# A change to a kernel

A Trainium2 kernel in raw Bass. Each change is traced through the code before it is run; then its result is given, and at the end why.

## The inputs

From the reference program:

~~~python
D_MODEL = 1024
BATCH = 1
SEQ = 512
DEPTH = 2
MIX_WIDTH = D_MODEL
A_HEADS = 4
A_HEAD_DIM = MIX_WIDTH // 2 // A_HEADS
A_WIDTH = A_HEADS * A_HEAD_DIM
B_HEADS = 4
B_HEAD_DIM = MIX_WIDTH // 2 // B_HEADS
B_WIDTH = B_HEADS * B_HEAD_DIM
IN_AB = A_WIDTH + 2 * B_WIDTH
CONV_WIDTH = 31
POOL_WINDOWS = (2, 4, 8, 16)
C_GROUPS = len(POOL_WINDOWS)
C_GROUP_DIM = D_MODEL // C_GROUPS
D_FF = int(math.ceil((8 * D_MODEL / 3) / 256) * 256)
N_EVEN = (DEPTH + 1) // 2
N_ODD = DEPTH // 2
RMS_EPS = 1e-6
LN_EPS = 1e-5
GRID_W = 64
CTX_LEN = 256
N_MIXERS = 2
BLOCK = 128
WINDOW = 128
HEAD_DIM = 64
A_HEADS_2 = D_MODEL // HEAD_DIM
A_KV_HEADS = max(1, A_HEADS_2 // 8)
B_HEADS_2 = D_MODEL // (2 * HEAD_DIM)
D_FF_2 = 4 * D_MODEL
N_MOD = 6
ROPE_BASE = 10000.0
SUBLN_EPS = 1e-5
NEG_INF = -1e30
DEEPNORM_ALPHA = (2 * DEPTH) ** 0.25
DEEPNORM_BETA = (8 * DEPTH) ** -0.25
N_A_LAYERS = (DEPTH + 1) // 2
N_B_LAYERS = DEPTH // 2
_drawn_inputs = setup_inputs
def setup_inputs(seed=0):
    out = dict(first_inputs(seed))
    for name, value in second_inputs(seed + 1).items():
        if name != "x":
            out[name + "_2"] = value
    return out
def setup_inputs(seed=0):
    import zlib
    import numpy as np
    out = dict(_drawn_inputs(seed))
    spreads = {}
    factors = {'conv_b': 3.7,
     'conv_ln_b': 7.282,
     'ctx_2': 3.409,
     'b_ada_2': 3.13,
     'a_wq_2': 5.403,
     'a_wk_2': 5.316,
     'a_sink_2': 8.0,
     'b_lq1_2': 64.0,
     'b_lk1_2': 64.0,
     'b_lq2_2': 8.0,
     'b_lk2_2': 64.0,
     'b_subln_g_2': 8.0}
    for name, (base, spread) in spreads.items():
        noise = np.random.default_rng([zlib.crc32(name.encode()), seed]).standard_normal(out[name].shape)
        drawn = base * np.exp(spread * noise) if base else spread * noise
        out[name] = __import__('jax').numpy.asarray(drawn.astype(out[name].dtype))
    for name, factor in factors.items():
        out[name] = (out[name] * factor).astype(out[name].dtype)
    return out
~~~

## The kernel

This version passes the check below. Parts that the changes do not touch are left out, as marked.

~~~python
import math
from contextlib import ExitStack
import numpy as np
import concourse.bass as bass
import concourse.mybir as mybir
F32 = mybir.dt.float32
F32R = mybir.dt.float32r
BF16 = mybir.dt.bfloat16
ALU = mybir.AluOpType
ACT = mybir.ActivationFunctionType
AX_X = mybir.AxisListType.X
P = 128
D = 1024
KT = D // P
T = 512
C = 256
TT = T + C
BLK = 2048
HALF = BLK // 2
RING = 3
QT = T // P
NTT = TT // P
DH = 64
HEADS_A = 4
TAPS = 31
PADC = TAPS // 2
UP = T + 2 * PADC
EDGE = 8
# ... lines 29 to 45 left out
SUB_OVER = 2.0 ** 48
Q_TILES = [*range(QT, NTT), *range(QT)]
UNITS = [(g, e, n, h) for g in range(2) for e in range(2) for n in Q_TILES for h in range(4)]
N_UNITS = len(UNITS)
LEAD = 3
TAKE_AT = {first + 2 * h: (g, e, h) for first, g, e in ((15, 0, 1), (33, 1, 0), (63, 1, 1)) for h in range(4)}
KEYS_AT = 28
V_FIRST = 2
# ... lines 54 to 62 stand in the diff
B_WOUT = B_WIN + 6
FF_BLOCKS = 5 * FF_IT + 2
B_FF = [B_WOUT + 4, B_WOUT + 4 + FF_BLOCKS + 1]
B_POOL = B_FF[0] + FF_BLOCKS
B_KV = B_FF[1] + FF_BLOCKS
B_WQA = B_KV + 2
B_WOA = B_WQA + 4
ML_BLOCKS = 2 * ML_IT
# ... lines 71 to 74 left out
N_BLOCKS = B_ML1 + ML_BLOCKS
B_ML = [B_ML0, B_ML1]
def is_ada(b):
    for first in B_FF:
        at = b - first
# ... lines 80 to 86 left out
SPLITS = [0]
# ... lines 88 to 90 left out
ADA_GROUP = 32
# ... lines 92 to 101 left out
N_VEC = _n
def build(nc, ins, out):
    ctx = ExitStack()
    with ctx:
# ... lines 106 to 114 left out
        tiles = {n: KT for n in norms}
# ... lines 116 to 133 left out
        for kind, steps in (("ff", FF_IT), ("ml", ML_IT)):
            pair = (kind + "0", kind + "1")
# ... lines 136 to 147 left out
        def sem(name):
            name = shared.get(name, (name, 0))[0]
            if name not in sems:
                sems[name] = ctx.enter_context(nc.semaphore(name))
            return sems[name]
        def when(name, count):
            return sem(name), count + shared.get(name, (name, 0))[1]
        def block_used(b):
            return when("w_used", 2 * b + 2)
        def z_ready(engine, bank):
            if bank in (4, 7):
                engine.wait_ge(*when("w_used", 2 * B_POOL + (1 if bank == 4 else 2)))
            else:
                engine.wait_ge(*when("map_done", 1 if bank in (0, 2, 6) else 2 if bank in (1, 3) else 3))
        X = sb("X", [P, KT, TT])
        Ahi = sb("Ahi", [P, KT, TT], F32R)
        Ahi_at = nc.sbuf_base - 4 * KT * TT
        Alo = sb("Alo", [P, KT, TT], F32R)
        whi = sb("whi", [P, RING, BLK], F32R)
        raw = sb("raw", [P, RING, BLK])
        wlo = nc.alloc_sbuf_tensor_at("wlo", [P, RING, BLK], F32R, offset=nc.sbuf_base - 4 * RING * BLK)
        tmp = sb("tmp", [P, 4, TT])
# ... lines 170 to 173 left out
        vec = sb("vec", [P, N_VEC])
        ident = sb("ident", [P, P])
        ones = sb("ones", [P, P])
        epsr = sb("epsr", [P, 3])
# ... lines 178 to 187 left out
        ARENA = 16128
        arena = sb("arena", [P, ARENA])
        arena_at = nc.sbuf_base - 4 * ARENA
        def carve(at, *shape):
            n = int(np.prod(shape))
            assert at + n <= ARENA, (at, shape)
# ... lines 194 to 199 left out
        hhi = nc.alloc_sbuf_tensor_at("hhi", [P, 3, 2, TT], F32R, offset=arena_at)
        hlo = nc.alloc_sbuf_tensor_at("hlo", [P, 3, 2, TT], F32R, offset=arena_at + 4 * 6 * TT)
        H_END = 12 * TT
        csil, _ = carve(ARENA - KT * ADA_GROUP, KT, ADA_GROUP)
        halves, HALVES_END = carve(H_END, 2, TT)
        dft, at = carve(0, 2, QT, T)
        upad, at = carve(at, 4, UP)
        conv, at = carve(at, 4, T)
        pf, at = carve(at, 4, T)
        zz, at = carve(at, 2, QT * 256)
        csd, at = carve(at, 256)
# ... lines 211 to 216 stand in the diff
        wins, at = carve(HALVES_END, 4, BANDW)
        eye, at = carve(at, BANDW)
        assert at <= HALVES_END + 4 * T
        ending = nc.alloc_sbuf_tensor_at("ending", [P, 2, 4, 2 * P], F32R, offset=arena_at + 4 * HALVES_END)
        arow, at = carve(HALVES_END + 4 * T, 2, 256)
        band = nc.alloc_sbuf_tensor_at("band", [P, 4, BANDW], F32R, offset=arena_at + 4 * at)
        edge = nc.alloc_sbuf_tensor_at("edge", [P, 4, 2, EDGE], F32R, offset=arena_at + 4 * (at + 4 * BANDW))
        icnt, at = carve(at + 4 * BANDW + 8 * EDGE, 4, 2 * EDGE)
        assert at <= ARENA - KT * ADA_GROUP
        O, O_END = carve(0, KT, TT)
        cosq, at = carve(HALVES_END, T)
        sinq, at = carve(at, T)
        masks, base = carve(at, 2, P)
        swapA = halves[:, :, 0:T]
        vT = tmp[:, 1, :]
        kh, kl = (std_r[:, :], Alo[:, 0, :]), (rstd_r[:, :], Alo[:, 1, :])
        probA = [tmp[:, i, 0:641] for i in (2, 3, 0, 1)]
        ptA0, at = carve(O_END, 5, T)
        assert at <= H_END
        kd, at = carve(base, 2, TT)
        vA, at = carve(at, NTT, P)
# ... lines 238 to 247 left out
        aT, at = carve(O_END, NTT, T)
        assert at <= H_END
        vB, at = carve(H_END, NTT, 256)
        assert at == HALVES_END
        q0 = nc.alloc_sbuf_tensor_at("q0", [P, KT, TT], F32R, offset=arena_at)
        at = base - 2 * P
        k012 = nc.alloc_sbuf_tensor_at("k012", [P, 3, TT], F32R, offset=arena_at + 4 * at)
        q1 = nc.alloc_sbuf_tensor_at("q1", [P, KT, 256], F32R, offset=arena_at + 4 * (at + 3 * TT))
        assert at + 3 * TT + KT * 256 <= ARENA
        qB = (q0[:, :, T:TT], q1[:, :, :])
        kB = [[k012[:, 0, :], k012[:, 1, :]], [k012[:, 2, :], rstd_r[:, :]]]
        ps = ctx.enter_context(nc.psum_tensor("ps", [P, 8, 512], F32))
        psf = ps[:, :, :].rearrange("p b n -> p (b n)")
        def turn_at(u):
            return 4 * 512 if u < 7 else 0
        def window(n):
            return (max(0, n - 1), min(QT, n + 2)) if n < QT else (0, 0)
        means, roots, inv = std[:, 0:TT // 4], std[:, 192:192 + TT // 4], std[:, 384:384 + TT // 4]
        def conv_root(h):
# ... lines 267 to 272 stand in the diff
            return [*range(*window(n)), *range(QT, NTT)]
        def scores_at(u, n):
            mid = 2 * (u % 2) * 512 + 512
            return mid if len(keys(n)) == 4 else mid + C - len(keys(n)) * P
        def v(name, i, n=1):
            a = _cols[name][0] + i
            return vec[:, a:a + n]
# ... lines 280 to 283 left out
        def _(sp):
            def load_small(name, dst):
                sp.dma_start(dst, ins[name]).then_inc(sem("small"), 16)
            def load(b, slot, half):
                sp.dma_start(raw[:, slot, half * HALF:(half + 1) * HALF],
                             ins["stream"][b, :, half * HALF:(half + 1) * HALF]).then_inc(sem(f"raw{slot}{half}"), 16)
            for h in range(2):
                sp.dma_start(X[:, 4 * h:4 * h + 4, 0:T], ins["xT"][:, 4 * h:4 * h + 4, :]).then_inc(sem(f"x{h}"), 16)
            sp.dma_start(ident[:, :], ins["ident"]).then_inc(sem("unit"), 16)
            sp.dma_start(vec[:, :], ins["vec"]).then_inc(sem("vec"), 16)
            for b in range(RING):
                for half in range(2):
                    load(b, b, half)
            load_small("csd", csd)
# ... lines 298 to 304 stand in the diff
                        load(RING * i + s, s, half)
            for b in range(N_BLOCKS // RING * RING, N_BLOCKS):
                for half in range(2):
                    sp.wait_ge(*when("w_used", 2 * (b - RING) + half + 1))
                    load(b, b % RING, half)
            for h in range(2):
                sp.wait_ge(*when("l4_res", 4 * h + 4))
                sp.dma_start(out[:, 4 * h:4 * h + 4, :], X[:, 4 * h:4 * h + 4, 0:T]).then_inc(sem("stored"), 16)
            sp.wait_ge(*when("stored", 32))
        @block.gpsimd
        def _(pool):
            def split(s, half, loaded, nth):
                part = slice(half * HALF, (half + 1) * HALF)
                pool.wait_ge(*when(f"raw{s}{half}", loaded))
                pool.sem_inc(sem("w_turn"), 1)
                pool.tensor_scalar(whi[:, s, part], raw[:, s, part], 1.0, 1.0, ALU.mult, ALU.mult).then_inc(sem("w_hi"), 1)
                pool.wait_ge(*when("w_hi", nth))
                pool.tensor_tensor(wlo[:, s, part], raw[:, s, part], whi[:, s, part], ALU.subtract).then_inc(sem("w_split"), 1)
# ... lines 323 to 325 left out
            def split_run(first, end):
                a, z = -(-first // RING), end // RING
                if z - a < 2:
                    for b in range(first, end):
                        split_block(b)
                    return
                for b in range(first, a * RING):
                    split_block(b)
                with pool.Fori(0, z - a) as i:
                    for s in range(RING):
                        split_block(a * RING + s, 2 * RING * i, i)
                for b in range(z * RING, end):
                    split_block(b)
# ... lines 339 to 352 left out
            def band_matrices():
                pool.wait_ge(*when("y_done", HEADS_A))
# ... lines 355 to 360 left out
                pool.tensor_scalar(eye[:, P:2 * P], ident[:, :], 1.0, None, ALU.mult).then_inc(sem("bands"), 1)
# ... lines 362 to 370 left out
                first, last = P - 2 * EDGE, 2 * P + 2 * EDGE
                for g in range(4):
# ... lines 373 to 376 left out
                    pool.tensor_tensor(wins[:, g, first:last], src[:, first - back:last - back],
                                       src[:, first + ahead:last + ahead], ALU.add).then_inc(sem("bands"), 1)
# ... lines 379 to 381 left out
                for g in range(4):
                    pool.wait_ge(*when("bands", 34 + g + 1))
                    pool.tensor_tensor(band[:, g, :], wins[:, g, :], eye, ALU.subtract).then_inc(sem("bands"), 1)
                pool.wait_ge(*when("bands", 42))
                for side in range(2):
                    own = band[:, :, P:3 * P] if side == 0 else band[:, :, 0:2 * P]
                    e0, r0 = (0, EDGE) if side == 0 else (2 * P - EDGE, 0)
                    rest = slice(r0, r0 + 2 * P - EDGE)
# ... lines 390 to 396 stand in the diff
            split_swiglu(1)
            split_run(B_KV, ring_end(B_WOA))
            for u in range(N_UNITS):
                pool.wait_ge(*when("denA", u + 1))
                prob = probA[u % 4][:, 1:1 + len(keys(UNITS[u][2])) * P]
                pool.tensor_scalar(prob, prob, sm[:, u % 8, 2:3], 1.0, ALU.mult, ALU.mult).then_inc(sem("pA"), 1)
            def norm_residual(name, use, cols):
                width = sum(n for _, n in cols)
                pool.wait_ge(*when(f"{name}_kept", 1))
                for i in range(KT + 1):
                    if i < KT:
                        pool.tensor_tensor(X[:, i, 0:width], X[:, i, 0:width], rstd[:, 0:width], ALU.mult).then_inc(sem(f"{name}_y"), 1)
                    if i >= 1:
                        pool.wait_ge(*when(f"{name}_y", i))
                        pool.tensor_scalar(X[:, i - 1, 0:width], X[:, i - 1, 0:width], rg[:, use, i - 1:i], rb[:, use, i - 1:i], ALU.mult,
                                           ALU.add).then_inc(sem(f"{name}_res"), 1)
            split_run(ring_end(B_WOA), ring_end(B_ML0 + 2))
            norm_residual("l1", 1, X_CTX)
            split_run(ring_end(B_ML0 + 2), ring_end(B_QKV + 2))
# ... lines 416 to 420 left out
        def _(pe):
            def product(dst, cols, b, off, rhs, k, kn):
                mm = None
                for w, part in ((whi, 0), (whi, 1), (wlo, 0)):
                    for c, (c0, n) in enumerate(cols):
                        mm = pe.matmul(dst[c], w[:, b % RING, off:off + P], rhs(k, part, c0, n),
                                       start=(k == 0 and w is whi and part == 0), stop=(k == kn - 1 and w is wlo))
                return mm
            def a_rhs(k, part, c0, n):
# ... lines 430 to 432 left out
            def columns(name, blocks, cols, dsts, ready=None):
                for k in range(KT):
                    if ready:
                        pe.wait_ge(*when(ready, k + 1))
                    for n, (ws, at) in enumerate(blocks):
                        if k % 4 == 0:
                            pe.wait_ge(*when("w_split", ws + (k // 4 + 1)))
                        for j in range(2):
                            mm = product(dsts[2 * n + j], cols, at, k * 256 + j * P, a_rhs, k, KT)
                            if j == 0 and k == KT - 1:
                                mm.then_inc(sem(name), 1)
                            if j == 1 and k == 3 and n == 0:
                                mm.then_inc(sem("w_used"), 1)
                            if j == 1 and k == KT - 1:
                                mm.then_inc(sem("w_used"), 2 if n else 1)
# ... lines 448 to 461 left out
            def norm_squares(name, cols):
                for k in range(KT):
                    pe.wait_ge(*when(f"{name}_sq", k + 1))
                    quarters(SQUARES[name], cols, tmp[:, k % 4, :], k).then_inc(sem(f"{name}_sum"), 1)
# ... lines 466 to 475 left out
            def done(mm, name, ends_block):
                mm.then_inc(sem("w_used" if ends_block else name), 2 if ends_block else 1)
            def dense(name, b0, cols, ready, first_two=True):
                slots = 8 // len(cols)
                dst = [[ps[:, (j % slots) * len(cols) + c, 0:n] for c, (_, n) in enumerate(cols)] for j in range(8)]
                blocks = [(SPLITS[b0 + i], b0 + i) for i in range(4)]
                for i in ((0, 2, 3) if ready else range(4)):
# ... lines 483 to 485 left out
                    columns(f"{name}_done", blocks[i:i + 1 + both], cols, dst[2 * i:], ready if both else None)
            pe.wait_ge(*when("setup", 1))
            pe.wait_ge(*when("unit", 16))
            norm_squares("n1", X_ONLY)
            win = [(SPLITS[B_WIN + i], B_WIN + i) for i in range(6)]
            banks = [[ps[:, j, :]] for j in range(8)]
            columns("win_done", win[0:2], X_ONLY, banks[0:4], "n1_out")
            columns("win_done", win[2:3], X_ONLY, banks[4:6])
# ... lines 494 to 500 stand in the diff
                mm = pe.matmul(ps[:, 4 + c, :], csd[:, c * P:(c + 1) * P], fmap, start=True, stop=True)
            mm.then_inc(sem("csm_done"), 1)
            for h in range(HEADS_A):
# ... lines 504 to 577 stand in the diff
                    for g in range(4):
                        k = 4 * half + g
                        mm = pe.matmul(ps[ADA_GROUP * g:ADA_GROUP * (g + 1), 6 + e, 0:256], csil[:, k, :],
                                       raw[:, at % RING, k * 256:(k + 1) * 256], start=(half == 0), stop=(half == 1),
                                       skip_group_check=True)
                    mm.then_inc(sem("w_used"), 1)
            def ada_select(name, pairs):
                pe.wait_ge(*when(f"{name}_arow", 2 * pairs))
# ... lines 586 to 589 left out
            def down_job(name, i, ws, at, m, rhs, cols, slots):
                if m % 4 == 0:
                    pe.wait_ge(*when("w_split", ws + (m // 4 + 1)))
# ... lines 593 to 596 left out
                mm.then_inc(sem("w_used" if m % 4 == 3 else f"{name}_down"), 1)
            def swiglu(f, name, ready):
                B0 = B_FF[f]
                def up(i, at, more, rounds):
                    for part in range(2):
                        ada(at + 2 * part, part, rounds)
                        pe.wait_ge(*when(f"{name}_silu" if part == 0 else f"{name}_mul", 2 * i))
# ... lines 604 to 614 left out
                def step(i, at, s, more=0, rounds=0):
                    pe.wait_ge(*when(f"{name}_ada", i + 1))
                    up(i + 1, at, more, rounds)
                    down(i, at + 4, s, more)
# ... lines 619 to 640 left out
            def pool_turned():
                pe.wait_ge(*when("n3_row", 1))
                pe.matmul(ps[:, 7, 0:QT], std[:, 0:P], ident[:, 0:P:32], start=True, stop=True,
                          skip_group_check=True).then_inc(sem("n3_col"), 1)
# ... lines 645 to 675 left out
                    pool_features(1, (2,)).then_inc(sem("w_used"), 1)
# ... lines 677 to 682 left out
            pool_features(3, (3,)).then_inc(sem("w_used"), 1)
# ... lines 684 to 695 left out
            mm.then_inc(sem("w_used"), 2)
# ... lines 697 to 736 left out
            def window_values(four, part):
# ... lines 738 to 742 left out
                for t in range(len(ks)):
                    if t // 2 == part:
                        heads = ptA[four % 2][:, t, :].rearrange("p (a h q) -> p h a q", a=2, h=2)
# ... lines 746 to 753 left out
            for u in range(N_UNITS + LEAD + 3):
# ... lines 755 to 764 left out
                four, part = divmod(u - LEAD - 4, 4)
# ... lines 766 to 878 left out
        def _(act):
            def copy(dst, src, scale=1.0):
                return act.activation(dst, src, ACT.Copy, scale=scale)
# ... lines 882 to 890 left out
            def norm_std(name, width, eps):
                act.wait_ge(*when(f"{name}_sum", KT))
                act.activation(roots[:, 0:width // 4], ps[:, SQUARES[name], 0:width // 4], ACT.Sqrt, scale=1.0 / D,
                               bias=epsr[:, eps:eps + 1]).then_inc(sem(f"{name}_std"), 1)
            def split_hi(name, src, ready, each, width):
                for k in range(KT):
                    act.wait_ge(*when(ready, each * (k + 1)))
                    copy(Ahi[:, k, 0:width], src(k)).then_inc(sem(f"{name}_hi"), 1)
# ... lines 899 to 905 left out
            def split_hi_modulated(name, use, cols):
                for nth, part in enumerate(PASSES[name]):
                    for k in range(KT):
                        act.wait_ge(*when(f"{name}_m", len(part) * (nth * KT + k + 1)))
                        for c in part:
                            c0, n = cols[c]
                            mm = act.activation(Ahi[:, k, c0:c0 + n], tmp[:, k % 4, c0:c0 + n], ACT.Identity,
                                                bias=s2[:, use, k, c:c + 1])
                        mm.then_inc(sem(f"{name}_hi"), 1)
            def layernorm(name, cols, use):
                width = sum(n for _, n in cols)
                act.wait_ge(*when(f"{name}_part", 1))
                copy(means[:, 0:width // 4], ps[:, PARTS[name], 0:width // 4]).then_inc(sem(f"{name}_parts"), 1)
# ... lines 919 to 923 left out
                for k in range(KT):
                    act.wait_ge(*when(f"{name}_y", k + 1))
                    act.activation(X[:, k, 0:width], X[:, k, 0:width], ACT.Identity,
                                   bias=v("ln2_b", KT + k)).then_inc(sem(f"{name}_res"), 1)
            act.wait_ge(*when("setup", 4))
            rms("n1", "x", 0)
            act.wait_ge(*when("lam", 2))
            act.activation(lamt[:, 2:4], lamt[:, 0:2], ACT.Exp).then_inc(sem("lam"), 1)
            for t, j in enumerate((2, 3, 6, 7)):
                if j % 2:
                    act.wait_ge(*block_used(B_WIN + j // 2))
                else:
                    act.wait_ge(*when("win_done", j // 2 + 1))
                act.activation(tmp[:, t, 0:T], ps[:, j, :], ACT.Sigmoid).then_inc(sem("sig"), 1)
            act.wait_ge(*when("csm_done", 1))
            for c in range(2):
                copy(csm[:, :, c * P:(c + 1) * P], ps[:, 4 + c, :].rearrange("p (h e) -> p h e", h=HEADS_A)).then_inc(sem("csm"), 1)
            for h in range(HEADS_A):
                j = 8 + h
                if j % 2:
# ... lines 944 to 950 stand in the diff
                    act.wait_ge(*when("y_done", h - 1))
                zb = (4 + 2 * (h % 2)) * 512
# ... lines 953 to 983 stand in the diff
                    for e in range(2):
                        act.wait_ge(*block_used(b_a + gap * e))
                        copy(arow[:, e, :], ps[:, 6 + e, 0:256]).then_inc(sem(f"{name}_arow"), 1)
                def step(i, b, slot, first):
                    rows(b, 1 if first else 2)
                    for j in range(2):
                        if j:
                            act.wait_ge(*block_used(b + 2 if first else b + 1))
                        else:
                            act.wait_ge(*when(f"{name}_up", 2 * i + 1))
                        if not first:
                            act.wait_ge(*when(f"{name}_mul", 2 * i + j - 1))
                        act.activation(tmp[:, 2 + j, 0:T], ps[:, j, :], ACT.Silu).then_inc(sem(f"{name}_silu"), 1)
                    for j in range(2):
                        act.wait_ge(*when(f"{name}_mul", 2 * i + j + 1))
                        copy(hhi[:, slot, j, 0:T], tmp[:, j, 0:T]).then_inc(sem(f"{name}_hi"), 1)
                step(0, B0, 0, True)
                with act.Fori(0, FF_IT // 3) as p:
# ... lines 1002 to 1011 left out
            for k in range(KT):
                act.wait_ge(*when("ff0_dfree", 8 * FF_IT + k + 1))
                copy(Ahi[:, k, 0:T], X[:, k, 0:T], v("mix_g", KT + k)).then_inc(sem("n3_hi"), 1)
                if k >= 4:
                    act.wait_ge(*when("n3_sum", k - 3))
                act.activation(tmp[:, k % 4, 0:T], X[:, k, 0:T], ACT.Square).then_inc(sem("n3_sq"), 1)
            act.wait_ge(*when("n3_sum", KT))
            copy(std[:, 0:P], ps[:, 7, 0:P]).then_inc(sem("n3_row"), 1)
            act.wait_ge(*when("n3_col", 1))
            act.activation(sm[:, 0, 0:QT], ps[:, 7, 0:QT], ACT.Sqrt, scale=1.0 / D, bias=epsr[:, 0:1]).then_inc(sem("n3_std"), 1)
# ... lines 1022 to 1027 left out
            for name, dst in (("cosq", cosq), ("sinq", sinq), ("masks", masks.rearrange("p a k -> p (a k)"))):
                act.dma_start(dst, ins[name]).then_inc(sem("tables"), 16)
# ... lines 1030 to 1053 left out
            def take_query(g, e, h):
                half = slice(DH * (h % 2), DH * (h % 2) + DH)
# ... lines 1056 to 1110 left out
            def mlp(l, name, cols):
                B0 = B_ML[l]
                width = sum(n for _, n in cols)
                def step(i, b_u, slot, first):
                    for j in range(2):
                        if j:
                            act.wait_ge(*block_used(b_u))
                        else:
                            act.wait_ge(*when(f"{name}_up", i + 1))
                        if not first:
                            act.wait_ge(*when(f"{name}_mul", 2 * i + j - 1))
                        for c, (c0, n) in enumerate(cols):
                            mm = act.activation(tmp[:, 2 + j, c0:c0 + n], ps[:, j * len(cols) + c, 0:n], ACT.Relu)
                        mm.then_inc(sem(f"{name}_relu"), 1)
                    for j in range(2):
                        act.wait_ge(*when(f"{name}_mul", 2 * i + j + 1))
                        copy(hhi[:, slot, j, 0:width], tmp[:, j, 0:width]).then_inc(sem(f"{name}_hi"), 1)
# ... lines 1128 to 1215 left out
        def _(dve):
            def split_lo(out_sem, hi_sem, k, src, width):
                dve.wait_ge(*when(hi_sem, k + 1))
                dve.tensor_tensor(Alo[:, k, 0:width], src, Ahi[:, k, 0:width], ALU.subtract).then_inc(sem(out_sem), 1)
# ... lines 1220 to 1223 left out
            def scaled(name, k, g, dst, width=T):
# ... lines 1225 to 1246 left out
            def layernorm(name, cols, use):
                width = sum(n for _, n in cols)
                dve.wait_ge(*when(f"{name}_mu", 1))
                for k in range(KT):
                    for c, (c0, n) in enumerate(cols):
                        dve.scalar_tensor_tensor(out=X[:, k, c0:c0 + n], in0=ps[:, MEAN[name] + c, 0:n], scalar=-1.0 / D,
                                                 in1=X[:, k, c0:c0 + n], op0=ALU.mult, op1=ALU.add).then_inc(sem(f"{name}_d"), 1)
# ... lines 1254 to 1265 left out
                for k in range(KT):
                    scaled(name, k, ("ln2_g", KT), X[:, k, 0:width], width).then_inc(sem(f"{name}_y"), 1)
            dve.memset(ones[:, :], 1.0).then_inc(sem("setup"), 1)
            for i, e in enumerate((RMS_EPS, LN_EPS, LN_EPS * SUB_SCALE * SUB_SCALE)):
                dve.memset(epsr[:, i:i + 1], e).then_inc(sem("setup"), 1)
            dve.memset(upad, 0.0).then_inc(sem("upad"), 1)
            dve.memset(csil, 0.0).then_inc(sem("csil"), 1)
            dve.wait_ge(*when("vec", 16))
# ... lines 1274 to 1277 left out
            dve.tensor_reduce(lamt[:, 0:2], products, AX_X, ALU.add).then_inc(sem("lam"), 1)
            rms("n1", ("mix_g", 0))
            dve.wait_ge(*when("lam", 3))
            dve.tensor_tensor(lamt[:, 4:5], lamt[:, 2:3], lamt[:, 3:4], ALU.subtract).then_inc(sem("lam"), 1)
            dve.wait_ge(*when("lam", 4))
            dve.tensor_scalar(lamt[:, 5:6], lamt[:, 4:5], LAM_INIT, -1.0, ALU.add, ALU.mult).then_inc(sem("lam"), 1)
            dve.tensor_scalar(lamt[:, 6:7], v("subln_g", 0), 1.0 - LAM_INIT, SUB_SCALE, ALU.mult, ALU.mult).then_inc(sem("lam"), 1)
            dve.wait_ge(*when("upad", 1))
            w = _cols["conv_w"][0]
            def gated(t):
                dve.wait_ge(*when("sig", t + 1))
                dve.tensor_tensor(upad[:, t, PADC:PADC + T], ps[:, t % 2 + 4 * (t // 2), :], tmp[:, t, 0:T],
                                  ALU.mult).then_inc(sem("u"), 1)
            def taps(pair, done, tap):
# ... lines 1292 to 1309 stand in the diff
                dve.reciprocal(conv_inv(h), conv_root(h)).then_inc(sem("crstd"), 1)
# ... lines 1311 to 1336 stand in the diff
            for h in range(2, 4):
                split_lo("mix_out", "mix_hi", 4 + h, tmp[:, h, 0:T], T)
            dve.wait_ge(*when("unit", 16))
            dve.tensor_reduce(sel[:, :], ident[:, :].rearrange("p (g c) -> p c g", g=P // ADA_GROUP)[:, 0:2, :], AX_X,
                              ALU.add).then_inc(sem("sel"), 1)
            for j in range(8):
                if j % 2:
# ... lines 1344 to 1350 stand in the diff
                def mods(pair):
                    dve.wait_ge(*when(f"{name}_sel", pair + 1))
                    a = _cols["b_ada"][0] + f * 2 * N_MOD * KT
                    dve.tensor_tensor(modT[:, f, bass.ds(4 * pair, 4), :].rearrange("p k s -> p (k s)"), ps[:, 6, 0:8],
                                      vec[:, bass.ds(8 * pair + a, 8)], ALU.add).then_inc(sem(f"{name}_ada"), 1)
                def hidden(i, b_u, j, first=False):
                    if j:
# ... lines 1358 to 1361 left out
                    if not first:
                        dve.wait_ge(*when(f"{name}_h", 2 * i + j - 1))
                    dve.tensor_tensor(tmp[:, j, 0:T], ps[:, 2 + j, :], tmp[:, 2 + j, 0:T], ALU.mult).then_inc(sem(f"{name}_mul"), 1)
                def hidden_lo(i, slot, j):
                    dve.wait_ge(*when(f"{name}_hi", 2 * i + j + 1))
                    dve.tensor_tensor(hlo[:, slot, j, 0:T], tmp[:, j, 0:T], hhi[:, slot, j, 0:T],
                                      ALU.subtract).then_inc(sem(f"{name}_h"), 1)
                def add_down(i, b_d, m):
                    if m % 4 == 3:
                        dve.wait_ge(*when("w_used", 2 * b_d + (m // 4 + 1)))
# ... lines 1372 to 1374 left out
                    dve.tensor_tensor(X[:, m, 0:T], ps[:, 4 + m % 2, :], X[:, m, 0:T], ALU.add).then_inc(sem(f"{name}_dfree"), 1)
                def step(i, b, slot):
                    for j in range(2):
                        hidden(i + 1, b + 3, j)
                    mods(i + 1)
                    for m in range(KT):
                        add_down(i, b + 4, m)
                        if m < 2:
                            hidden_lo(i + 1, slot, m)
# ... lines 1384 to 1474 left out
                dve.scalar_tensor_tensor(out=X[:, k, 0:T], in0=X[:, k, 0:T], scalar=rg[:, 0, k:k + 1], in1=norm_scale("n5", 0, T),
                                         op0=ALU.mult, op1=ALU.mult).then_inc(sem("n5_res"), 1)
# ... lines 1477 to 1493 left out
            def take_query(g, e, h):
                half = slice(DH * (h % 2), DH * (h % 2) + DH)
# ... lines 1496 to 1517 left out
            for u in range(N_UNITS + LEAD + 4):
# ... lines 1519 to 1532 left out
                four, part = divmod(u - LEAD - 7, 4)
# ... lines 1534 to 1721 left out
def stream(a):
    blocks = []
    win = by_inputs(a["w_in_ab"][0])
# ... lines 1725 to 1768 left out
def kernel(**inputs):
# ... lines 1770 to 1779 left out
    ins = {n: nc.dram_tensor(f"in_{n}", x.shape, F32, kind="ExternalInput").ap() for n, x in arrays.items()}
# ... lines 1781 to 1784 left out
~~~

## The check

Each version is built for the chip and then run in the instruction-level simulator with its race detector on. The run must end, and the outputs must be finite and agree with the reference within bounds. A version can fail by a data race, a semaphore race, a deadlock, NaN or inf, wrong values, a read of memory that it has not written, or a refusal by the build. The simulator fills memory that was never written with NaN and refuses most reads of bytes that still belong to an earlier tile. The race detector takes semaphore waits and drains, with what follows from them, as order. Queue order serves between TensorE's matmuls and transposes, except in the row-tile case below; on another engine it does not order a compute instruction's write after an earlier compute instruction's read, whatever the distance. It also counts as data races, when nothing orders them, two engines on one PSUM bank and 32-partition quadrant, reads included; two matmuls from different row tiles of one tiling mode into one bank and quadrant; and two Pool instructions in which different Q7 cores both read or both write the same 16 partitions, the cores being counted from each operand's start partition. A wait on an engine's compute instruction covers its earlier compute instructions. Most reads of SBUF or PSUM bytes last written under another tensor's name are refused, padding included.

## Change 1, to the kernel above

~~~diff
--- before.py
+++ after.py
@@ -54,9 +54,16 @@
 TURNED_B = [[], [], [0], [1], [2], [3], [], [4], [5], [6, 7]]
 X_ONLY = [(0, T)]
 X_CTX = [(0, T), (T, C)]
+WOUT_BANK = (6, 7, 4, 5, 0, 1, 2, 3)
+PF_BANK = (0, 1, 6, 7)
+CONV_BANK = 2
+GATES_AT = 14
+LO_AT = {14: 0, 18: 1, 22: 2, 26: 3}
+NORM_AT = {19: "centred", 23: "inverse", 26: "scaled"}
+LAST_LO_AT = 29
 PARTS = {"l1": 0, "l2": 0, "l3": 0, "l4": 0}
 MEAN = {"l1": 2, "l2": 2, "l3": 1, "l4": 1}
-SQUARES = {"n1": 6, "n2": 0, "n4": 0, "n5": 0, "l1": 0, "l2": 0, "l3": 2, "l4": 2}
+SQUARES = {"n1": 6, "n2": 6, "n4": 0, "n5": 0, "l1": 0, "l2": 0, "l3": 2, "l4": 2}
 RSTD = {"n1": 7, "n2": 5, "n4": 5, "n5": 3, "l1": 4, "l2": 4, "l3": 4, "l4": 3}
 PASSES = {"l1": [(0, 1)], "l2": [(0,), (1,)], "l3": [(0,)], "n5": [(0, 1)]}
 B_WIN = 0
@@ -211,6 +218,10 @@
         fmap, at = carve(at, 4 * P)
         csm, at = carve(at, 4, 256)
         assert at <= ARENA - KT * ADA_GROUP
+        w9 = nc.alloc_sbuf_tensor_at("w9", [P, BLK], F32, offset=arena_at)
+        w9lo = nc.alloc_sbuf_tensor_at("w9lo", [P, BLK], F32R, offset=arena_at)
+        w9hi = nc.alloc_sbuf_tensor_at("w9hi", [P, BLK], F32R, offset=arena_at + 4 * BLK)
+        assert 2 * BLK <= 2 * QT * T
         zhi = nc.alloc_sbuf_tensor_at("zhi", [P, QT, D], F32R, offset=arena_at)
         zlo = nc.alloc_sbuf_tensor_at("zlo", [P, QT, D], F32R, offset=arena_at + 4 * QT * D)
         assert 2 * QT * D <= H_END
@@ -267,6 +278,8 @@
             return std[:, h % 2 * P:h % 2 * P + P]
         def conv_inv(h):
             return std[:, 2 * P + h % 2 * P:3 * P + h % 2 * P]
+        def norm_bank(h):
+            return 4 + h if h < 2 else h
         def norm_scale(name, c0, n):
             return psf[:, RSTD[name] * 512 + c0:RSTD[name] * 512 + c0 + n]
         def keys(n):
@@ -298,7 +311,21 @@
             load_small("fmap", fmap)
             sp.dma_start(dft.rearrange("p a b c -> p (a b c)"), ins["dft"]).then_inc(sem("dft"), 16)
             sp.dma_start(X[:, :, T:TT], ins["ctxT"]).then_inc(sem("tables"), 16)
-            with sp.Fori(1, N_BLOCKS // RING) as i:
+            last = B_WOUT + 3
+            for b in range(RING, last):
+                for half in range(2):
+                    sp.wait_ge(*when("w_used", 2 * (b - RING) + half + 1))
+                    load(b, b % RING, half)
+            sp.wait_ge(*when("y_done", HEADS_A))
+            for half in range(2):
+                part = slice(half * HALF, (half + 1) * HALF)
+                sp.dma_start(w9[:, part], ins["stream"][last, :, part]).then_inc(sem(f"raw{last % RING}{half}"), 16)
+            for b in range(last + 1, last + RING):
+                for half in range(2):
+                    sp.wait_ge(*when("w_used", 2 * (b - RING) + half + 1))
+                    load(b, b % RING, half)
+            assert (last + RING) % RING == 0
+            with sp.Fori((last + RING) // RING, N_BLOCKS // RING) as i:
                 for s in range(RING):
                     for half in range(2):
                         sp.wait_ge(*when("w_used", 2 * RING * i + (2 * (s - RING) + half + 1)))
@@ -390,7 +417,14 @@
                     pool.tensor_scalar(ending[:, side, :, rest], own[:, :, rest], 1.0, None, ALU.mult).then_inc(sem("bands"), 1)
                     pool.tensor_tensor(ending[:, side, :, e0:e0 + EDGE], own[:, :, e0:e0 + EDGE], edge[:, :, side, :],
                                        ALU.add).then_inc(sem("bands"), 1)
-            split_run(0, B_FF[0])
+            split_run(0, B_WOUT + 3)
+            for half in range(2):
+                b = B_WOUT + 3
+                part = slice(half * HALF, (half + 1) * HALF)
+                pool.wait_ge(*when(f"raw{b % RING}{half}", 16 * (b // RING) + 16))
+                pool.tensor_scalar(w9hi[:, part], w9[:, part], 1.0, 1.0, ALU.mult, ALU.mult).then_inc(sem("w_hi"), 1)
+                pool.wait_ge(*when("w_hi", SPLITS[b] + half + 1))
+                pool.tensor_tensor(w9lo[:, part], w9[:, part], w9hi[:, part], ALU.subtract).then_inc(sem("w_split"), 1)
             band_matrices()
             split_swiglu(0)
             split_block(B_POOL)
@@ -494,7 +528,8 @@
             columns("win_done", win[3:4], X_ONLY, banks[6:8])
             pe.wait_ge(*when("u", 2))
             columns("win_done", win[4:5], X_ONLY, banks[0:2])
-            columns("win_done", win[5:6], X_ONLY, banks[2:4])
+            pe.wait_ge(*when("sig", 4))
+            columns("win_done", win[5:6], X_ONLY, banks[6:8])
             pe.wait_ge(*when("small", 16 * N_SMALL))
             pe.wait_ge(*when("u", 4))
             for c in range(2):
@@ -504,74 +539,79 @@
                 pe.wait_ge(*when("pf", h + 1))
                 if h == 0:
                     pe.wait_ge(*when("csm", 2))
+                elif h == 1:
+                    pe.wait_ge(*when("pf", HEADS_A))
                 else:
-                    if h >= 2:
-                        pe.wait_ge(*when("z", h - 1))
+                    pe.wait_ge(*when("z", h - 1))
                 zb = (4 + 2 * (h % 2)) * 512
                 for t in range(QT):
                     mm = pe.matmul(psf[:, zb + t * 256:zb + (t + 1) * 256], pf[:, h, t * P:(t + 1) * P], csm[:, h, :],
                                    start=True, stop=True)
                 mm.then_inc(sem("z_done"), 1)
-            for h in range(HEADS_A):
+            def fourier(h):
                 pe.wait_ge(*when("z", h + 1))
-                if h == 0:
-                    pe.wait_ge(*when("dft", 16))
+                if h >= 2:
+                    pe.wait_ge(*when("mix_out", h - 1))
                 for t in range(QT):
                     for c in range(2):
-                        mm = pe.matmul(ps[:, h, :], zz[:, h % 2, t * 256 + c * P:t * 256 + (c + 1) * P], dft[:, c, t, :],
+                        mm = pe.matmul(ps[:, h % 2, :], zz[:, h % 2, t * 256 + c * P:t * 256 + (c + 1) * P], dft[:, c, t, :],
                                        start=(t == 0 and c == 0), stop=(t == QT - 1 and c == 1))
                 mm.then_inc(sem("y_done"), 1)
-            def conv_mean(h):
-                pe.wait_ge(*when("conv", h + 1))
-                if h >= 2:
-                    pe.wait_ge(*when("cy", h - 1))
-                pe.matmul(ps[:, 6 + h % 2, :], ones[:, :], conv[:, h, :], start=True, stop=True).then_inc(sem("cmu"), 1)
-            def conv_squares(h):
-                pe.wait_ge(*when("csq", h + 1))
-                for q in range(4):
-                    mm = pe.matmul(ps[32 * q:32 * q + 32, 5, h % 2 * P:h % 2 * P + P], ones[:, 0:32], tmp[:, h, q * P:(q + 1) * P],
-                                   start=True, stop=True, skip_group_check=True)
-                mm.then_inc(sem("cvar"), 1)
-            def conv_spread(h):
-                pe.wait_ge(*when("crstd", h + 1))
-                for q in range(4):
-                    mm = pe.matmul(ps[:, 6 + h % 2, q * P:(q + 1) * P], ident[:, 32 * q:32 * q + 1].to_broadcast([P, P]),
-                                   conv_inv(h), start=True, stop=True, skip_group_check=True)
-                mm.then_inc(sem("cspread"), 1)
-            def wout(j, first, end):
-                for k in range(first, end):
-                    pe.wait_ge(*when("mix_out", k + 1))
-                    if k % 4 == 0 or k == first:
-                        pe.wait_ge(*when("w_split", SPLITS[B_WOUT + j // 2] + k // 4 + 1))
-                    mm = product([ps[:, j, :]], X_ONLY, B_WOUT + j // 2, k * 256 + j % 2 * P, a_rhs, k, KT)
-                if end == KT:
-                    mm.then_inc(sem("w_used" if j % 2 else "wout_done"), 2 if j % 2 else 1)
-            for h in range(2):
-                conv_mean(h)
-            pe.wait_ge(*when("mix_out", 4))
-            wout(0, 0, 4)
-            for h in range(2):
-                conv_squares(h)
-            wout(1, 0, 4)
-            for h in range(2):
-                conv_spread(h)
-            for j in range(2, 5):
-                wout(j, 0, 4)
-            for j in range(5):
-                wout(j, 4, 6)
-            for h in range(2, 4):
-                conv_mean(h)
-            for h in range(2, 4):
-                conv_squares(h)
-            for h in range(2, 4):
-                conv_spread(h)
-            pe.wait_ge(*when("cstd", 4))
-            wout(5, 0, 6)
-            for j in range(6):
-                wout(j, 6, KT)
-            for j in range(6, 8):
-                pe.wait_ge(*when("cy", j - 3))
-                wout(j, 0, KT)
+            def conv_means(heads):
+                for h in heads:
+                    pe.wait_ge(*when("conv", h + 1))
+                    pe.matmul(ps[:, norm_bank(h), :], ones[:, :], conv[:, h, :], start=True, stop=True).then_inc(sem("cmu"), 1)
+            def conv_squares(heads):
+                for h in heads:
+                    pe.wait_ge(*when("csq", h + 1))
+                    for q in range(4):
+                        mm = pe.matmul(ps[32 * q:32 * q + 32, norm_bank(h), 0:P], ones[:, 0:32], tmp[:, h, q * P:(q + 1) * P],
+                                       start=True, stop=True, skip_group_check=True)
+                    mm.then_inc(sem("cvar"), 1)
+            def conv_spread(heads):
+                for h in heads:
+                    pe.wait_ge(*when("crstd", h + 1))
+                    for q in range(4):
+                        mm = pe.matmul(ps[:, norm_bank(h), q * P:(q + 1) * P], ident[:, 32 * q:32 * q + 1].to_broadcast([P, P]),
+                                       conv_inv(h), start=True, stop=True, skip_group_check=True)
+                    mm.then_inc(sem("cspread"), 1)
+            def wout(tiles, first, end):
+                for j in tiles:
+                    b = B_WOUT + j // 2
+                    for k in range(first, end):
+                        pe.wait_ge(*when("mix_out", k + 1))
+                        if k % 4 == 0 or k == first:
+                            pe.wait_ge(*when("w_split", SPLITS[b] + k // 4 + 1))
+                        at = k * 256 + j % 2 * P
+                        hi, lo = (w9hi, w9lo) if j >= 6 else (whi[:, b % RING, :], wlo[:, b % RING, :])
+                        for w, a in ((hi, Ahi), (hi, Alo), (lo, Ahi)):
+                            mm = pe.matmul(ps[:, WOUT_BANK[j], :], w[:, at:at + P], a[:, k, 0:T],
+                                           start=(k == 0 and w is hi and a is Ahi), stop=(k == KT - 1 and w is lo))
+                    if end == KT:
+                        mm.then_inc(sem("w_used" if j % 2 else "wout_done"), 2 if j % 2 else 1)
+            pe.wait_ge(*when("dft", 16))
+            fourier(0)
+            fourier(1)
+            pe.wait_ge(*when("z", 3))
+            conv_means((0, 1))
+            fourier(2)
+            conv_squares((0, 1))
+            fourier(3)
+            conv_spread((0, 1))
+            pe.wait_ge(*when("z", 4))
+            wout((0, 1), 0, 4)
+            pe.wait_ge(*when("cy", 2))
+            wout((2, 3), 0, 4)
+            conv_means((2, 3))
+            wout((0, 1, 2), 4, 6)
+            conv_squares((2, 3))
+            wout((3,), 4, 6)
+            wout((4,), 0, 6)
+            conv_spread((2, 3))
+            wout((5,), 0, 6)
+            pe.wait_ge(*when("cy", 4))
+            wout((6, 7), 0, 6)
+            wout(range(8), 6, KT)
             def ada(at, e, rounds=0):
                 for half in range(2):
                     pe.wait_ge(*when(f"raw{at % RING}{half}", 16 * rounds + (16 * (at // RING) + 16)))
@@ -944,7 +984,7 @@
                     act.wait_ge(*block_used(B_WIN + j // 2))
                 else:
                     act.wait_ge(*when("win_done", j // 2 + 1))
-                copy(pf[:, h, :], ps[:, h, :]).then_inc(sem("pf"), 1)
+                copy(pf[:, h, :], ps[:, PF_BANK[h], :]).then_inc(sem("pf"), 1)
             def fourier_mid(h):
                 act.wait_ge(*when("z_done", h + 1))
                 if h >= 2:
@@ -953,31 +993,39 @@
                 copy(zz[:, h % 2, :], psf[:, zb:zb + 1024]).then_inc(sem("z"), 1)
             def fourier_out(h):
                 act.wait_ge(*when("y_done", h + 1))
-                copy(Ahi[:, h, 0:T], ps[:, h, :]).then_inc(sem("mix_hi"), 1)
+                copy(Ahi[:, h, 0:T], ps[:, h % 2, :]).then_inc(sem("mix_hi"), 1)
+            def conv_squared(heads):
+                for h in heads:
+                    act.wait_ge(*when("cd", h + 1))
+                    act.activation(tmp[:, h, 0:T], conv[:, h, :], ACT.Square).then_inc(sem("csq"), 1)
+            def conv_roots(heads):
+                for h in heads:
+                    act.wait_ge(*when("cvar", h + 1))
+                    act.activation(conv_root(h), ps[:, norm_bank(h), 0:P], ACT.Sqrt, scale=1.0 / P,
+                                   bias=epsr[:, 1:2]).then_inc(sem("cstd"), 1)
+            def conv_out(heads):
+                for h in heads:
+                    act.wait_ge(*when("cy", h + 1))
+                    act.activation(tmp[:, h, 0:T], conv[:, h, :], ACT.Silu, bias=v("conv_ln_b", h)).then_inc(sem("csilu"), 1)
+                for h in heads:
+                    act.wait_ge(*when("csilu", h + 1))
+                    copy(Ahi[:, 4 + h, 0:T], tmp[:, h, 0:T]).then_inc(sem("mix_hi"), 1)
             fourier_mid(0)
             fourier_mid(1)
-            for h in range(2, HEADS_A):
-                fourier_mid(h)
-                fourier_out(h - 2)
+            fourier_mid(2)
+            fourier_out(0)
+            fourier_mid(3)
+            fourier_out(1)
+            conv_squared((0, 1))
             fourier_out(2)
+            conv_roots((0, 1))
             fourier_out(3)
-            for pair in ((0, 1), (2, 3)):
-                for h in pair:
-                    act.wait_ge(*when("cd", h + 1))
-                    act.activation(tmp[:, h, 0:T], conv[:, h, :], ACT.Square).then_inc(sem("csq"), 1)
-                for h in pair:
-                    act.wait_ge(*when("cvar", pair[1] + 1))
-                    act.activation(conv_root(h), ps[:, 5, h % 2 * P:h % 2 * P + P], ACT.Sqrt, scale=1.0 / P,
-                                   bias=epsr[:, 1:2]).then_inc(sem("cstd"), 1)
-                for h in pair:
-                    act.wait_ge(*when("cy", h + 1))
-                    act.activation(tmp[:, h, 0:T], conv[:, h, :], ACT.Silu, bias=v("conv_ln_b", h)).then_inc(sem("csilu"), 1)
-                for h in pair:
-                    act.wait_ge(*when("csilu", h + 1))
-                    copy(Ahi[:, 4 + h, 0:T], tmp[:, h, 0:T]).then_inc(sem("mix_hi"), 1)
-                if pair == (0, 1):
-                    act.wait_ge(*when("csil", 1))
-                    act.activation(csil[:, :, 0:2], v("c", 0, 2 * KT).rearrange("p (k s) -> p k s", s=2), ACT.Silu).then_inc(sem("csil"), 1)
+            conv_out((0, 1))
+            act.wait_ge(*when("csil", 1))
+            act.activation(csil[:, :, 0:2], v("c", 0, 2 * KT).rearrange("p (k s) -> p k s", s=2), ACT.Silu).then_inc(sem("csil"), 1)
+            conv_squared((2, 3))
+            conv_roots((2, 3))
+            conv_out((2, 3))
             def swiglu(f, name):
                 B0 = B_FF[f]
                 def rows(b_a, gap):
@@ -1292,18 +1340,20 @@
                 for n, t in enumerate(pair):
                     at = w + t * TAPS + tap
                     shifted = upad[:, t, tap:tap + T]
+                    sums = ps[:, CONV_BANK + n, :]
                     if tap == 0:
                         dve.wait_ge(*when("u", t + 1))
-                        dve.tensor_scalar(conv[:, t, :], shifted, vec[:, at:at + 1], v("conv_b", t), ALU.mult,
-                                          ALU.add).then_inc(sem("tap"), 1)
+                        if t >= 2:
+                            dve.wait_ge(*when("conv", t - 1))
+                        dve.tensor_scalar(sums, shifted, vec[:, at:at + 1], v("conv_b", t), ALU.mult, ALU.add).then_inc(sem("tap"), 1)
                         continue
                     dve.wait_ge(*when("tap", done + n - 1))
-                    mm = dve.scalar_tensor_tensor(out=conv[:, t, :], in0=shifted, scalar=vec[:, at:at + 1], in1=conv[:, t, :],
-                                                  op0=ALU.mult, op1=ALU.add)
-                    mm.then_inc(sem("conv" if tap == TAPS - 1 else "tap"), 1)
+                    last = tap == TAPS - 1
+                    dve.scalar_tensor_tensor(out=conv[:, t, :] if last else sums, in0=shifted, scalar=vec[:, at:at + 1], in1=sums,
+                                             op0=ALU.mult, op1=ALU.add).then_inc(sem("conv" if last else "tap"), 1)
             def centred(h):
                 dve.wait_ge(*when("cmu", h + 1))
-                dve.scalar_tensor_tensor(out=conv[:, h, :], in0=ps[:, 6 + h % 2, :], scalar=-1.0 / P, in1=conv[:, h, :],
+                dve.scalar_tensor_tensor(out=conv[:, h, :], in0=ps[:, norm_bank(h), :], scalar=-1.0 / P, in1=conv[:, h, :],
                                          op0=ALU.mult, op1=ALU.add).then_inc(sem("cd"), 1)
             def inverse(h):
                 dve.wait_ge(*when("cstd", h + 1))
@@ -1311,26 +1361,27 @@
             def scaled_conv(h):
                 dve.wait_ge(*when("cspread", h + 1))
                 dve.wait_ge(*when("cd", h + 1))
-                dve.scalar_tensor_tensor(out=conv[:, h, :], in0=conv[:, h, :], scalar=v("conv_ln_g", h), in1=ps[:, 6 + h % 2, :],
+                dve.scalar_tensor_tensor(out=conv[:, h, :], in0=conv[:, h, :], scalar=v("conv_ln_g", h), in1=ps[:, norm_bank(h), :],
                                          op0=ALU.mult, op1=ALU.mult).then_inc(sem("cy"), 1)
+            steps = {"centred": centred, "inverse": inverse, "scaled": scaled_conv}
             gated(0)
             gated(1)
             for tap in range(TAPS):
                 taps((0, 1), 2 * tap, tap)
-                if tap == 13:
+                if tap == GATES_AT:
                     gated(2)
                     gated(3)
             for tap in range(TAPS):
                 taps((2, 3), 2 * (TAPS - 1) + 2 * tap, tap)
-                if tap in (9, 13, 18, 22):
-                    h = (9, 13, 18, 22).index(tap)
-                    split_lo("mix_out", "mix_hi", h, ps[:, h, :], T)
-                for at, step in ((23, centred), (25, inverse), (28, scaled_conv)):
-                    if tap == at:
-                        for h in range(2):
-                            step(h)
-            for h in range(2):
-                split_lo("mix_out", "mix_hi", 4 + h, tmp[:, h, 0:T], T)
+                if tap in LO_AT:
+                    h = LO_AT[tap]
+                    split_lo("mix_out", "mix_hi", h, ps[:, h % 2, :], T)
+                if tap in NORM_AT:
+                    for h in range(2):
+                        steps[NORM_AT[tap]](h)
+                if tap == LAST_LO_AT:
+                    for h in range(2):
+                        split_lo("mix_out", "mix_hi", 4 + h, tmp[:, h, 0:T], T)
             for step in (centred, inverse, scaled_conv):
                 for h in range(2, 4):
                     step(h)
@@ -1344,7 +1395,7 @@
                     dve.wait_ge(*block_used(B_WOUT + j // 2))
                 else:
                     dve.wait_ge(*when("wout_done", j // 2 + 1))
-                dve.tensor_tensor(X[:, j, 0:T], ps[:, j, :], X[:, j, 0:T], ALU.add).then_inc(sem("wout_evac"), 1)
+                dve.tensor_tensor(X[:, j, 0:T], ps[:, WOUT_BANK[j], :], X[:, j, 0:T], ALU.add).then_inc(sem("wout_evac"), 1)
             def swiglu(f, name):
                 B0 = B_FF[f]
                 dve.sem_inc(sem(f"{name}_dfree"), 8)
~~~

### Trace

1. Hunks in order.
 - Constants: bank maps WOUT_BANK, PF_BANK, CONV_BANK; tap schedule; SQUARES n2 0→6.
 - Arena: w9, w9lo and w9hi at its start, over dft.
 - norm_bank: heads 0..3 to banks 4, 5, 2, 3.
 - SP: loads 3..8 unrolled, block 9 into w9 after `y_done`, then 10 and 11, then the Fori.
 - Pool: blocks 0..8 split in the ring, block 9 into w9hi/w9lo.
 - PE: win[5] to banks 6, 7; fourier in banks h%2; conv statistics and wout reordered.
 - ACT: pf from PF_BANK, split conv helpers.
 - DVE: taps accumulate in PSUM banks 2, 3; split_lo, norm steps and evacuation moved.

2. Arena size: dft holds 2*4*512 = 4096 floats and 2*BLK = 4096. Is dft still read when w9 lands? SP waits `y_done` 4, raised by the last matmul of fourier(3). PE matmuls complete in order, so all dft reads are over. Later hhi lies on the same bytes. Its first write follows an ACT wait on `ff0_mul`, hence `ff0_up`, issued by PE after wout. Closed.

3. Names: DMA writes w9, Pool reads w9 into w9hi, then w9lo overwrites the same half. Half 1 of w9 remains under its own name until it is read. PE reads w9hi and w9lo only. Before the low half, `w_hi` is awaited at SPLITS[9]+half+1. Two increments each of `w_hi` and `w_split` keep later counts. The new split omits `sem_inc(sem("w_turn"), 1)`; no printed line waits on w_turn, so nothing follows from that.

4. `w_used`: wout ends with `range(8), 6, KT`, so j = 1, 3, 5, 7 bring it to 14, 16, 18, 20. Loads 10 and 11 need 15..18; load 12 needs 19 and 20. `assert (last + RING) % RING == 0` gives 12%3 = 0, and the Fori starts at 4. No block is skipped.

5. Win banks: block 4 in 0, 1 after `u` 2; block 5 in 6, 7 after `sig` 4, when ACT has read 6 and 7. PF_BANK (0, 1, 6, 7) matches. Conv sums at tap 0 in banks 2, 3 wait `u` t+1, and gated(t) itself waited `sig` t+1, so ACT has read bank 2+t. The csd matmuls use 4, 5 after `u` 4, raised by the gates at tap 14.

6. Tap counts: first pair, tap 1, n=0: done=2, waits `tap` 1. Tap 0 to 29 give 60 increments; tap 30 raises `conv`. Second pair, tap 1, n=0: 62-1 = 61, the increment of t=2's tap 0. Tap 0 for t=2 waits `conv` 1, the last use of bank 2. The last tap, 30, reads one PSUM input and writes SBUF conv. DVE may write fp32 to PSUM, as the Trainium skill's PSUM page says. Closed.

7. z matmuls: h=1 waits `pf` 4, freeing 6, 7; h=2 waits `z` 1, h=3 `z` 2. fourier(0), (1) use banks 0, 1 after pf. conv_means(0, 1) use banks 4, 5 after `z` 3. fourier(2) waits `mix_out` 1, after both ACT and DVE have read bank 0.

8. Is there a cycle around taps 14..29? Tap 14 needs `mix_hi` 1 (y_done 1). Tap 18 needs fourier_out(1). Tap 19 needs cmu 1, 2, issued before fourier(2). ACT then squares, takes y_done 3, which needs mix_out 1. Tap 22 follows. PE squares, ACT roots, tap 23 inverse. fourier(3) needs mix_out 2, then out(3), then tap 26 lo 3 and scaled after cspread. Tap 29 needs mix_hi 5, 6 after `cy` 1, 2. No cycle.

9. wout: banks 6, 7 after `z` 4; 4, 5 after `cy` 2; 0, 1 after mix_out 4, already met; 2, 3 after `cy` 4. conv_means(2, 3) follow `conv` 3, 4. The conv_squares write quadrants of banks 2, 3 after `csq`, which follows `cd`. Spread follows `crstd`, hence `cstd`. Each open wout group has its own bank, so no start clears another's bits. `w is hi` compares the same object, so start and stop fall at k=0 and k=7.

10. n2 squares in bank 6: evacuation j=0 reads bank 6 first, and n2's first square needs X[:, 0]. ada also uses bank 6, but the swiglu preamble is left out.

11. Semaphore of block 9: slot 9%3 = 0, so both halves raise raw00/raw01, as do blocks 0, 3, 6. Pool waits 16*(6//3)+16 = 48 for block 6 and 64 for block 9. Previously load 9 waited `w_used` 13/14, which followed block 6's use, hence its split and Pool's wait for 48. Now its only new gate is `y_done` 4. Does that imply Pool's wait for 48 has passed?

12. Back from `y_done` 4: fourier(3) needs z 4 and mix_out 2; conv_squares and conv_means need DVE and ACT. These chains reach PE's win columns, whose last Pool wait is for `w_split` of block 5. Pool's block 6 wait comes after that. The first wait on `w_split` of block 6 is in wout((0, 1), 0, 4), after fourier(3). SP itself never waits on raw. Nothing printed orders load 9 after block 6's load or after Pool's wait.

13. So with block 6's load still in flight, load 9 may raise raw00 too, and 48 can be met by block 9's increments. Does sharing the SP queue help? The Trainium skill's DMA page says completion is not FIFO per issuing engine and asks for one semaphore per in-flight slot. In time, block 6 lands long before conv ends, so the values would likely be right; the order still lacks a wait.

14. Forecast: banks, counts and order trace clean, and no deadlock appears. The one open place is raw00/raw01, where the wait for 48 and block 9's increments are unordered. A detector that follows only waits should report a semaphore race. The remaining doubt is whether it takes two DMAs of one queue as ordered.

Verdict before the run: it fails with a semaphore race (chance of passing: 36 in 100).

### Result

The version failed with a semaphore race.

~~~text
SemaphoreRace: SP (I-110) increments semaphore 104:raw00 from 48 to 64 and is not ordered after Pool (I-206)'s wait for it >= 48, which can be met by SP (I-98) (incremented it to 48) and also by this update: on hardware the wait may pass after either.
~~~

## Trying a fix

Steps 11 to 13 found this fault: SP (I-98) is block 6's load and SP (I-110) block 9's, with Pool (I-206) waiting for 48 on `raw00`. Before loading block 9, SP must wait for Pool's split of block 6; `w_split` supplies that for both halves.

~~~diff
--- before.py
+++ after.py
@@ -318,4 +318,5 @@
                     load(b, b % RING, half)
             sp.wait_ge(*when("y_done", HEADS_A))
+            sp.wait_ge(*when("w_split", SPLITS[last - RING] + 2))
             for half in range(2):
                 part = slice(half * HALF, (half + 1) * HALF)
~~~

Pool raises this `w_split` count only after its waits for 48 on both `raw00` and `raw01`, so block 9's increments become ordered after them. Block 6's load and split need only block 3's `w_used`, so no cycle arises. The count is the one PE awaits for block 6. The remaining risk is a second fault hidden by the first, perhaps around bank 6 in the left-out preamble; it weighs little. Chance of passing: 83 in 100.

The patched version passed the check.

The run confirms that the wait on `w_split` removes the semaphore race and that the check finds no second fault behind it; the patched version was not run on a chip. The body of `split_block` and the filling of `SPLITS` are left out, so the counts for block 6 rest on the message, PE's waits and the printed split of block 9. The patch cures the fault and keeps the change whole. Its `+ 2` also holds block 9's half 0 until block 6's half 1 is split, a little more order than needed: the wait could stand inside the `half` loop with `+ half + 1`.

## Why change 1 failed

Where loads share a semaphore, an increment that a wait for at least a count did not count must be ordered after that wait, or after the increments which that wait counted. The race detector's message applies this rule.

In the passing kernel load 9 waited for `w_used` 13 or 14. PE raises that after using block 6, which needs `w_split`, and Pool raises `w_split` after its raw wait. The new gate dropped that chain.

The Trainium skill's DMA page supports the rule on the chip: two DMAs in flight on one semaphore can let a wait pass before the earlier data has landed, so Pool could split stale `raw`. That needs load 6 still in flight when load 9's increments arrive; no chip run tested this.

The trace in hindsight. The forecast was right. Step 11 decided it by asking whether `y_done` 4 implies Pool's wait, and step 12 answered no. The message confirms this for `raw00`; `raw01` is raised by the same loop under the same gate. Step 10 rested on a swiglu preamble that is left out, and step 13's "block 6 lands long before conv ends" is a guess about time. The result settles the doubt in step 14: one SP queue is not taken as order between these two loads' increments of `raw00`. The patched version passed, which agrees with the clean trace of banks, counts and waits elsewhere.

To carry over. When a load that shares a semaphore with an earlier load gets a new gate, check that the gate still follows the consumer's wait for the earlier count, or the increments which that wait counted, not merely that the destination buffer is free.
